# A change to a kernel

A Trainium2 kernel in raw Bass. Each change is traced through the code before it is run; then its result is given, and at the end why.

## The inputs

From the reference program:

~~~python
D_MODEL = 1024
BATCH = 1
SEQ = 256
DEPTH = 2
GRID_W = 64
CTX_LEN = 256
EPS = 1e-6
ROPE_BASE = 10000.0
QBLK = 128
HEAD_DIM = 64
SWA_HEADS = 4
SWA_KV_HEADS = 2
WINDOW = 128
DIFF_HEADS = 4
DIFF_QK_DIM = 32
DIFF_V_DIM = 64
MLA_HEADS = 4
MLA_Q_RANK = 192
MLA_KV_RANK = 128
MLA_NOPE = 64
MLA_ROPE = 32
MLA_V = 64
GDN_HEADS = 4
GDN_DK = 64
GDN_DV = 64
GDN_CONV = 5
GDN_CHUNK = 64
GDN_QKV = 2 * GDN_HEADS * GDN_DK + GDN_HEADS * GDN_DV
N_EXPERTS = 64
N_GROUPS = 8
TOPK_GROUPS = 4
TOP_K = 6
EXPERT_FF = 256
SHARED_FF = 256
ROUTED_SCALE = 2.5
MOE_BLOCK = 128
IN_SPLITS = (
    SWA_HEADS * HEAD_DIM,
    SWA_KV_HEADS * HEAD_DIM,
    SWA_KV_HEADS * HEAD_DIM,
    DIFF_HEADS * 2 * DIFF_QK_DIM,
    DIFF_HEADS * 2 * DIFF_QK_DIM,
    DIFF_HEADS * DIFF_V_DIM,
    MLA_Q_RANK,
    MLA_KV_RANK,
    MLA_ROPE,
    GDN_QKV,
    GDN_HEADS * GDN_DV,
    GDN_HEADS,
    GDN_HEADS,
    GDN_HEADS,
    GDN_HEADS,
)
IN_WIDTH = sum(IN_SPLITS)
~~~

The reference program's inputs, by name, type and shape:

~~~text
x: float32 [1, 256, 1024]
c: float32 [1, 1024]
ctx: float32 [1, 256, 1024]
c_ctx: float32 [1024]
w_ada: float32 [2, 1024, 6144]
b_ada: float32 [2, 6144]
norm1_g: float32 [2, 1024]
norm2_g: float32 [2, 1024]
w_in: float32 [2, 1024, 2672]
w_out: float32 [2, 1024, 1024]
swa_sinks: float32 [2, 4]
diff_lq1: float32 [2, 32]
diff_lk1: float32 [2, 32]
diff_lq2: float32 [2, 32]
diff_lk2: float32 [2, 32]
diff_norm_g: float32 [2, 64]
mla_q_norm_g: float32 [2, 192]
mla_kv_norm_g: float32 [2, 128]
mla_w_uq: float32 [2, 192, 384]
mla_w_ukv: float32 [2, 128, 512]
gdn_conv_w: float32 [2, 5, 768]
gdn_a_log_f: float32 [2, 4]
gdn_a_log_b: float32 [2, 4]
gdn_dt_bias_f: float32 [2, 4]
gdn_dt_bias_b: float32 [2, 4]
gdn_norm_g: float32 [2, 64]
moe_w_router: float32 [2, 1024, 64]
moe_bias: float32 [2, 64]
moe_w_gate: float32 [2, 64, 1024, 256]
moe_w_up: float32 [2, 64, 1024, 256]
moe_w_down: float32 [2, 64, 256, 1024]
shared_w_gate: float32 [2, 1024, 256]
shared_w_up: float32 [2, 1024, 256]
shared_w_down: float32 [2, 256, 1024]
final_norm_g: float32 [1024]
~~~

## The kernel

This version passes the check below. Parts that the changes do not touch are left out, as marked.

~~~python
from contextlib import ExitStack
import math
import numpy as np
import concourse.bass as bass
from concourse import mybir
from concourse.alu_op_type import AluOpType as ALU
ACT = mybir.ActivationFunctionType
AX = mybir.AxisListType
F32 = mybir.dt.float32
I32 = mybir.dt.int32
P = 128
D, KD = 1024, 1024 // P
SEQ = 256
T, NT, NLAT = 512, 4, 2
DEPTH = 2
IN_W = 2672
EPS = 1e-6
NE, TOPK, NG, TOPG = 64, 6, 8, 4
FF = 256
RING = 3
SLOT = KD * 768
# ... lines 22 to 28 stand in the diff
    whole = [(r,) for r in range(FIXED, full)]
    pairs = [(full + j, full + n + j) for j in range(n)]
# ... lines 31 to 37 stand in the diff
    return moe_units(l)[u][0]
SLOTS = 4
def loads_of(l):
    first, n = [], 0
# ... lines 42 to 96 left out
class Steps:
# ... lines 98 to 107 left out
    def done(self, engine, step, layer, *at, by=1):
        name = self.name(engine, step, layer)
        self.count[name] = self.count.get(name, 0) + by
        key = (engine, step, layer, *at)
        assert key not in self.seen, key
        self.seen[key] = self.count[name]
        return self.sem(name), by
    def after(self, engine, step, layer, *at):
        name = self.name(engine, step, layer)
        value = self.known[(engine, step, layer, *at)] if self.known else 1
# ... lines 118 to 127 stand in the diff
SLOT_OF, TURN_OF, BEFORE = {}, {}, {}
# ... lines 129 to 135 left out
def build(nc, io, out, known):
    with ExitStack() as ctx:
        st = Steps(nc, ctx, known)
        done, after = st.done, st.after
        def sb(name, n, parts=P, dt=F32):
            return ctx.enter_context(nc.sbuf_tensor(name, [parts, n], dt))
        h2_rows = nc.dram_tensor('h2_rows', (T, D), F32).ap()
        y_rows = nc.dram_tensor('y_rows', (CODES, D), F32).ap()
        cst = sb('cst', NC)
        ring = sb('ring', RING * SLOT)
        x_t = sb('x_t', KD * T)
        h_t = sb('h_t', KD * T)
        rows = [sb(f'rows{l}', P) for l in range(DEPTH)]
# ... lines 149 to 156 left out
        ARENA = 21296
        arena = sb('arena', ARENA)
        bank = [ctx.enter_context(nc.psum_tensor(f'bank{b}', [P, 512], F32)) for b in range(8)]
        def C(name):
            return cst[:, CO[name][0]:CO[name][1]]
        def area(at, *dims, parts=P, dt=None):
            n = int(np.prod(dims))
            assert at + n <= ARENA, (at, n)
            v = arena[0:parts, at:at + n]
            if dt is not None:
                v = v.bitcast(dt)
            if len(dims) == 2:
                v = v.rearrange("p (a b) -> p a b", b=dims[1])
            if len(dims) == 3:
                v = v.rearrange("p (a b c) -> p a b c", b=dims[1], c=dims[2])
            return v, at + n
        ident, ones = C('ident'), C('ones')
        xT = x_t[:].rearrange("p (c t) -> p c t", t=T)
        hT = h_t[:].rearrange("p (c t) -> p c t", t=T)
# ... lines 176 to 180 left out
        DZ, at = area(0, NT, 272)
        GP, at_gdn = area(at, 6, 520)
        x_rows, _ = area(at_gdn, NT, D)
        AV, at = area(at_gdn, NT, 128)
        BV, at = area(at, NT, 256)
        QMT, at_pa = area(at, 4, T, parts=96)
        CC, _ = area(at, NT, 352)
# ... lines 188 to 190 left out
        QM, _ = area(at_pa, NT, 384)
        PX3, _ = area(at_pa, 3, 512)
        PB, at_qa = area(at_pb, NT, 512)
        KMT, _ = area(at_pb, 4, T, parts=96)
# ... lines 195 to 200 stand in the diff
        DSQ, t_at = area(at_qa, NT * 4, 64)
        DS2, t_at = area(t_at, NT * 4, 64)
        DKT, at = area(at, 2, T)
        CQT0, _ = area(at, 512)
# ... lines 205 to 211 stand in the diff
        PXT, _ = area(at_kf, 4, 512)
        SM, at = area(at, 512)
        NEGM, at = area(at, NT, 16)
        SUMS, at = area(at, NT, 16)
        RINV, at = area(at, NT, 16)
        ESINK, at = area(at, NT, 4)
        SST, at = area(at, NT, 4)
        GT, _ = area(NT * 272, NT, 768)
        CV = ring[:, 2 * SLOT:2 * SLOT + 6 * T].rearrange("p (c t) -> p c t", t=T)
        at = at_gdn + 6 * T
        GQ, at = area(at, NT, 512, parts=64)
        GK, at = area(at, NT, 512, parts=64)
        GA, at = area(at, NT, 8)
        GG, at = area(at, NT, 8)
        GB, at = area(at, NT, 8)
        GC, at = area(at, NT, 8)
        GN, at = area(at, NT, 8)
        GW, at_w = area(at, NT * 8)
        QSQ, _ = area(at_w, NT * 8, 64)
        GSQ, _ = area(at_w, NT * 4, 64)
# ... lines 232 to 245 left out
        YT, _ = area(at_gdn, KD, T)
        rstd2_s, at = area(0, T)
        rstd2_t, at = area(at, T)
        LG, at = area(at, NT, 64)
        CH, at = area(at, NT, 64)
        TOP8, at = area(at, NT * 8, 8)
        GSC, at = area(at, NT, 8)
        GT8, at = area(at, NT, 8)
        GIX, at = area(at, NT, 8, dt=I32)
        GIF, at = area(at, NT, 8)
        GMK, at = area(at, NT, 8)
        OHG, at = area(at, NT * 4, 8)
        E8, at = area(at, NT, 8)
        EIX, at = area(at, NT, 8, dt=I32)
        EIF, at = area(at, NT, 8)
        OH, at = area(at, NT * 6, 64)
        OH2, at = area(at, NT * 6, 64)
        WK, at = area(at, NT, 6)
        WS, at = area(at, NT)
        VC, at = area(at, NT, 64)
        VT, at = (arena[0:NE, at:at + T], at + T)
        LST, at = (arena[0:NE, at:at + T], at + T)
        LEFT, at = area(at, 1)
        COLS = NE * (T // CAP + 1)
        KEYS, at = area(at, NE, parts=NE)
        PERM, at = area(at, NE, parts=NE)
        RANKC, at = area(at, 8, parts=NE)
        MASK, at = area(at, NT, NE)
        EID, at = area(at, NE, parts=1, dt=I32)
        CODI, at = (arena[:, at:at + COLS].bitcast(I32), at + COLS)
        TOKI, at = (arena[:, at:at + COLS].bitcast(I32), at + COLS)
# ... lines 277 to 286 stand in the diff
        hhT, at = area(at, 2, FF)
        extra_at = ARENA - SLOT
        assert at <= extra_at, (at, extra_at)
        yy = h_t[:, 0:3 * D].rearrange("p (a b) -> p a b", b=D)
# ... lines 291 to 297 stand in the diff
            return st.sem(f'slot{SLOT_OF[l, kind, j]}_loaded'), 48 * (TURN_OF[l, kind, j] + 1)
# ... lines 299 to 305 left out
        def expert_views(v):
            gu = v[:, 0:2 * KD * FF].rearrange("p (g k n) -> p g k n", g=2, n=FF)
            return gu, v[:, 2 * KD * FF:].rearrange("p (c n) -> p c n", n=D)
        MOD = [(0, j) for j in range(3)] + LATE
        def rows_engine(t):
# ... lines 311 to 316 stand in the diff
            return NLAT if latent(l) else NT
# ... lines 318 to 354 left out
        def _(sp):
            def load_chunk(l, kind, j):
                before = BEFORE[l, kind, j]
                if kind == 'router':
                    sp.wait_ge(*after('DVE', 'gdn.end', l))
                elif before:
                    sp.wait_ge(*freed(*before))
                elif l > 0:
                    sp.wait_ge(m_sem(l - 1, 'down_done'), len(moe_units(l - 1)))
                v, s = chunk(l, kind, j), st.sem(f'slot{SLOT_OF[l, kind, j]}_loaded')
                def put(dst, src):
                    sp.dma_start(dst, src).then_inc(s, 16)
                def by_rows(dst, src):
                    for k0, k1 in ((0, 3), (3, 6), (6, 8)):
                        put(dst[:, k0:k1], src[:, k0:k1])
                if kind == 'ada':
                    by_rows(kview(v, 768), io['w_ada'][l].rearrange("(k p) n -> p k n", p=P)[:, :, 768 * j:768 * j + 768])
                if kind == 'in':
                    src = io['w_in'][l].rearrange("(k p) n -> p k n", p=P)
                    a, b, more = WIN[j]
                    if more:
                        dst = kview(v[:, 0:KD * 368], 368)
                        put(dst[:, :, 0:b - a], src[:, :, a:b])
                        for k in (0, 4):
                            put(dst[:, k:k + 4, b - a:368], src[:, k:k + 4, more[0]:more[1]])
                    else:
                        by_rows(kview(v, 768), src[:, :, a:b])
                if kind == 'mla':
                    for q in range(2):
                        put(v[0:96, 384 * q:384 * q + 384], io['mla_w_uq'][l, 96 * q:96 * q + 96, :])
                    put(v[:, 768:1280], io['mla_w_ukv'][l])
                if kind == 'out':
                    by_rows(kview(v[:, 0:KD * 512], 512), io['w_out'][l].rearrange("(k p) n -> p k n", p=P)[:, :, 512 * j:512 * j + 512])
                if kind == 'router':
                    by_rows(kview(v[:, 0:KD * NE], NE), io['moe_w_router'][l].rearrange("(k p) n -> p k n", p=P))
                if kind == 'shared':
                    gu, dn = expert_views(v)
                    put(gu[:, 0], io['shared_w_gate'][l].rearrange("(k p) n -> p k n", p=P))
                    put(gu[:, 1], io['shared_w_up'][l].rearrange("(k p) n -> p k n", p=P))
                    put(dn, io['shared_w_down'][l].rearrange("(k p) n -> p k n", p=P))
# ... lines 395 to 397 left out
                                     'router': ('rt.logits', l, tiles(l) - 1), 'shared': ('sh.down', l, KD - 1)}[kind])
            def load_expert(l, e, n, gu_sem, dn_sem):
                gu, dn = expert_views(expert_slot(l, n))
# ... lines 401 to 405 left out
            def load_unit(l, u):
                unit, n0 = moe_units(l)[u], loads_of(l)[u]
                rows = [io[k][l] for k in ('moe_w_gate', 'moe_w_up', 'moe_w_down')]
                at_e = []
                for m, r in enumerate(unit):
                    n = n0 + m
                    if r < FIXED:
                        at_e.append([w[r] for w in rows])
                    else:
                        e = sp.value_load(EID[0:1, r:r + 1], min_val=0, max_val=NE - 1)
                        at_e.append([w[bass.ds(e, 1)].rearrange("o a b -> (o a) b") for w in rows])
                    gu, _ = expert_views(expert_slot(l, n))
                    if n >= SLOTS:
                        sp.wait_ge(m_sem(l, 'up_done'), unit_of(l, n - SLOTS) + 1)
                    elif n > 0:
                        sp.wait_ge(*freed(l, *EXPERT_AFTER[n]))
                    else:
                        sp.wait_ge(*after('DVE', 'gdn.end', l))
                    for g in range(2):
                        sp.dma_start(gu[:, g], at_e[m][g].rearrange("(p k) n -> p k n", k=KD)).then_inc(st.sem(f'gu{n % SLOTS}_loaded'), 16)
                for m, r in enumerate(unit):
                    n = n0 + m
                    _, dn = expert_views(expert_slot(l, n))
                    if n >= SLOTS:
                        sp.wait_ge(m_sem(l, 'down_done'), unit_of(l, n - SLOTS) + 1)
                    sp.dma_start(dn, at_e[m][2].rearrange("(p k) n -> p k n", k=2)).then_inc(st.sem(f'dn{n % SLOTS}_loaded'), 16)
            sp.dma_start(cst[:], io['cst']).then_inc(*done('DMA', 'cst.all', 0, by=16))
# ... lines 433 to 439 stand in the diff
                row(0, 48, r8(io['b_ada'][l]))
                row(48, 8, r8(io['norm1_g'][l]))
                row(56, 8, r8(io['norm2_g'][l]))
                row(64, 8, r8(io['final_norm_g']))
# ... lines 444 to 453 stand in the diff
                             'gdn_a_log_f', 'gdn_a_log_b', 'gdn_dt_bias_f', 'gdn_dt_bias_b'):
                    src = io[name][l:l + 1, :]
                    n = src.shape[1]
                    sp.dma_start(bc[l][:, q:q + n], io[name][l].partition_broadcast(P)
# ... lines 458 to 471 stand in the diff
                with sp.If(sp.value_load(flags[0:1, l:l + 1], min_val=0, max_val=NE * CODES) > 0):
                    with sp.Fori(0, NE) as e:
                        sp.wait_ge(m_sem(l, 'down_done'), rounds * e + n_units)
                        load_expert(l, e, 0, m_sem(l, 'more_loaded'), m_sem(l, 'more_loaded'))
                    sp.wait_ge(m_sem(l, 'down_done'), NE * rounds + n_units)
# ... lines 477 to 534 left out
        TR = ([(lambda i, h=h: PA[:, i, P * h:P * h + P], QAT[:, h], P, 64 ** -0.5)
# ... lines 536 to 541 left out
        TM = ([(lambda i, h=h: QM[:, i, 96 * h:96 * h + 96], QMT[:, h], 96, 96 ** -0.5) for h in range(4)]
# ... lines 543 to 567 left out
        def _(pe):
            def mm(o, a, b, first=True, last=True):
                return pe.matmul(o, a, b, start=first, stop=last)
            def tr(o, a):
                return pe.transpose(o, a, ident[0:a.shape[0], 0:a.shape[0]])
            def wait(*step):
                pe.wait_ge(*after(*step))
            def squares_sum(l, norm, n):
                for c in range(KD):
                    wait('ACT', norm + '.sq', l, c)
                    last = mm(bank[6][:, 0:n], ones, hT[:, c, 0:n], c == 0, c == KD - 1)
                last.then_inc(*done('PE', norm + '.sum', l))
# ... lines 580 to 587 left out
            def turn_modulation(t):
                lw, j = MOD[t]
# ... lines 590 to 604 left out
            for l in range(DEPTH):
                n_tok = P * tiles(l)
# ... lines 607 to 610 left out
                if l == 0:
                    for j in range(3):
# ... lines 613 to 621 stand in the diff
                def late_modulation(u):
                    if l == 0 and u % 2 == 0:
                        k = u // 2
                        if k >= 1:
                            wait('ACT', 'mod.rows', *LATE[k - 1])
# ... lines 627 to 733 left out
                wait('DVE', 'att.y', l, tiles(l) - 1, 1)
# ... lines 735 to 831 left out
                for i in range(tiles(l)):
                    for half in range(2):
                        if i >= 1:
                            wait('DVE' if half == 0 else 'ACT', 'rt.rows', l, i - 1, half)
                        for c in range(4):
                            last = tr(bank[2 + half][:, P * c:P * c + P], hT[:, 4 * half + c, P * i:P * i + P])
                        last.then_inc(*done('PE', 'rt.rows', l, i, half))
# ... lines 839 to 849 stand in the diff
                last.then_inc(*done('PE', 'rt.vt', l))
                wait('DVE', 'rt.mask', l)
                wait('ACT', 'rt.sig', l)
                for i in range(tiles(l)):
                    mm(bank[0][0:NE, 0:NE], ones[:, 0:NE], MASK[:, i, :], i == 0, i == tiles(l) - 1)
# ... lines 855 to 871 stand in the diff
                mm(bank[1][:, 0:full], LST[:, 0:CAP], PERM[:, 0:full])
# ... lines 873 to 880 stand in the diff
                    pe.wait_ge(m_sem(l, 'xgT_act'), u)
# ... lines 882 to 886 left out
                def up(u, r, unit, n0):
# ... lines 888 to 902 left out
                def down(u, r, unit, n0):
# ... lines 904 to 917 left out
                units, first_load = moe_units(l), loads_of(l)
                n_units = len(units)
                pe.wait_ge(m_sem(l, 'xg_loaded0'), 16)
# ... lines 921 to 926 stand in the diff
                for u in range(1, n_units + 1):
                    if u < n_units:
                        up(u, u % 2, units[u], first_load[u])
# ... lines 930 to 937 left out
                with pe.If(pe.value_load(flags[0:1, l:l + 1], min_val=0, max_val=NE * CODES) > 0):
# ... lines 939 to 942 left out
                    with pe.Fori(0, NE) as e:
                        for k in range(more):
# ... lines 945 to 949 left out
                            gu, _ = expert_views(expert_slot(l, 0))
# ... lines 951 to 963 left out
                wait('DVE', 'comb.x', l, tiles(l) - 1, KD - 1)
# ... lines 965 to 972 left out
        def _(dve):
            def wait(*step):
                dve.wait_ge(*after(*step))
            def copy_out(k, dst, src, factor=1.0):
                if factor == 1.0:
                    return dve.tensor_copy(dst, src)
                return dve.tensor_scalar(dst, src, factor, None, ALU.mult)
            def tt(o, a, b, op=ALU.mult):
                return dve.tensor_tensor(o, a, b, op)
            def stt(o, a, s, b, op0=ALU.mult, op1=ALU.mult):
                return dve.scalar_tensor_tensor(out=o, in0=a, scalar=s, in1=b, op0=op0, op1=op1)
            def bcast(v, *shape):
                return v.unsqueeze(len(v.shape)).broadcast_to(tuple(shape))
# ... lines 986 to 1011 left out
            dve.tensor_copy(cols[0][:], bank[0][:, 0:118]).then_inc(*done('DVE', 'start.cols', 0, 0))
            for c in range(1, KD, 2):
                wait('PE', 'start.x', 0, c)
                dve.tensor_copy(xT[:, c], bank[(c + 1) % 8][:]).then_inc(*done('DVE', 'start.x', 0, c))
            for l in range(DEPTH):
# ... lines 1017 to 1048 left out
                dve.tensor_scalar(b[:, 320:384], b[:, 320:384], 1.0 - lam_init, None, ALU.mult).then_inc(*done('DVE', 'lam.gain', l))
# ... lines 1050 to 1077 left out
                    dve.tensor_copy(cols[1][:], bank[6][:, 384:502]).then_inc(*done('DVE', 'start.cols', 0, 1))
# ... lines 1079 to 1140 left out
                            dve.tensor_reduce(NEGM[:, i, m:m + 1], src, AX.X, ALU.max, negate=True).then_inc(*done('DVE', 'att.max', l, u))
# ... lines 1142 to 1149 left out
                                dve.tensor_reduce(RINV[:, i, m:m + 1], src, AX.X, ALU.max).then_inc(*done('DVE', 'att.rowmax', l, u))
# ... lines 1151 to 1159 left out
                        dve.tensor_copy(PXT[:, u % 4, 0:n], bank[4 + u % 2][:, 0:n]).then_inc(*done('DVE', 'att.pt', l, u))
# ... lines 1161 to 1200 left out
                dve.tensor_reduce(GNS[:, 0:4 * nt], DSQ[:, 0:4 * nt, :], AX.X, ALU.add).then_inc(*done('DVE', 'dif.ss', l))
# ... lines 1202 to 1211 left out
                tt(GA, ga, per_tile(b[:, 652:660]), ALU.add).then_inc(*done('DVE', 'gate.a', l))
                wait('DVE', 'gate.a', l)
                dve.tensor_scalar(GN, GA, -1.0, None, ALU.mult).then_inc(*done('DVE', 'gate.n', l))
# ... lines 1215 to 1217 left out
                dve.tensor_scalar(GB, GB, 1.0, None, ALU.add).then_inc(*done('DVE', 'gate.b1', l))
# ... lines 1219 to 1223 left out
                stt(GG, GA, -1.0, per_tile(NEXP)).then_inc(*done('DVE', 'gate.g', l))
                wait('DVE', 'gate.beta', l)
                dve.tensor_scalar(GN, GB, -1.0, None, ALU.mult).then_inc(*done('DVE', 'gate.nb', l))
                for n in range(1, 8, 2):
                    wait('PE', 'gt.unit', l, n)
                    dve.tensor_copy(GT[:, n // 2, 512:768], bank[n][:, 0:256]).then_inc(*done('DVE', 'gt.out', l, n))
                wait('ACT', 'qk.sq', l)
                dve.tensor_reduce(GW, QSQ, AX.X, ALU.add).then_inc(*done('DVE', 'qk.ss', l))
# ... lines 1232 to 1235 left out
                dve.tensor_scalar(gw3[:, :, 0:4], gw3[:, :, 0:4], 64 ** -0.5, None, ALU.mult).then_inc(*done('DVE', 'qk.qscale', l))
# ... lines 1237 to 1241 left out
                    dve.tensor_copy(GK[:, n // 2, :], bank[n][0:64, :]).then_inc(*done('DVE', 'gq.out', l, n))
                wait('PE', 'gc.unit', l)
                dve.tensor_copy(GC, bank[0][:, 0:32].rearrange("p (i n) -> p i n", n=8)).then_inc(*done('DVE', 'gc.out', l))
# ... lines 1245 to 1325 left out
                dve.tensor_reduce(GNS[:, 0:4 * nt], GSQ[:, 0:4 * nt, :], AX.X, ALU.add).then_inc(*done('DVE', 'gout.ss', l))
# ... lines 1327 to 1338 left out
                    dve.tensor_copy(YT[:, c, 0:n_tok], bank[c % 4][:, 0:n_tok]).then_inc(*done('DVE', 'yt.out', l, c))
# ... lines 1340 to 1347 left out
                for c in range(KD):
                    for g in streams:
                        q = slice(SEQ * g, SEQ * g + SEQ)
# ... lines 1351 to 1359 stand in the diff
                wait('DVE', 'rt.choice', l)
# ... lines 1361 to 1365 left out
                tt(GSC[:, 0:nt], TOP8[:, 0:8 * nt, 0].rearrange("p (i g) -> p i g", g=8), TOP8[:, 0:8 * nt, 1].rearrange("p (i g) -> p i g", g=8),
                   ALU.add).then_inc(*done('DVE', 'rt.group', l))
# ... lines 1368 to 1376 left out
                dve.tensor_copy(GIF[:, 0:nt], GIX[:, 0:nt]).then_inc(*done('DVE', 'rt.gfloat', l))
# ... lines 1378 to 1387 left out
                dve.tensor_scalar(GMK[:, 0:nt], GMK[:, 0:nt], -1.0, 1e30, ALU.add, ALU.mult).then_inc(*done('DVE', 'rt.gbig', l))
# ... lines 1389 to 1400 left out
                dve.tensor_copy(EIF[:, 0:nt], EIX[:, 0:nt]).then_inc(*done('DVE', 'rt.efloat', l))
# ... lines 1402 to 1407 left out
                tt(OH2[:, 0:6 * nt], OH[:, 0:6 * nt], bcast(C('codes')[:, 0:6 * nt], P, 6 * nt, NE)).then_inc(*done('DVE', 'rt.coded', l))
                wait('DVE', 'rt.coded', l)
                for i in range(nt):
                    last = dve.tensor_reduce(VC[:, i, :], OH2[:, 6 * i:6 * i + 6, :].rearrange("p k e -> p e k"), AX.X, ALU.add)
# ... lines 1412 to 1428 stand in the diff
                wait('PE', 'rt.counts', l)
                stt(KEYS, bank[0][0:NE, 0:NE], float(NE), C('order')[0:NE], ALU.mult, ALU.add)
                stt(RANKC[:, 0:1], bank[0][0:NE, NE:NE + 1], float(NE), C('order_col')[0:NE], ALU.mult, ALU.add)
                dve.tensor_copy(RANKC[:, 1:2], bank[0][0:NE, NE:NE + 1]).then_inc(*done('DVE', 'rt.keys', l))
                wait('DVE', 'rt.keys', l)
                dve.tensor_scalar(KEYS, KEYS, RANKC[:, 0:1], None, ALU.is_gt).then_inc(*done('DVE', 'rt.above', l))
                wait('DVE', 'rt.above', l)
                dve.tensor_reduce(RANKC[:, 2:3], KEYS, AX.X, ALU.add).then_inc(*done('DVE', 'rt.rank', l))
# ... lines 1437 to 1441 left out
                stt(RANKC[:, 4:5], RANKC[:, 1:2], -float(HALF), RANKC[:, 3:4], ALU.add, ALU.add).then_inc(*done('DVE', 'rt.over', l))
                wait('DVE', 'rt.over', l)
# ... lines 1444 to 1465 stand in the diff
                dve.tensor_scalar(CODI[:, 0:n_units], bank[1][:, 0:n_units], -1.0, float(CODES), ALU.mult, ALU.add
# ... lines 1467 to 1472 stand in the diff
                def inner(e, r):
# ... lines 1474 to 1525 left out
                dve.tensor_copy(HR[:, i, 0:512], bank[2 * i][:]).then_inc(*done('DVE', 'fin.rows', 0, i, 0))
        @block.scalar
        def _(act):
            def wait(*step):
                act.wait_ge(*after(*step))
            def copy_out(dst, src, factor=1.0):
                return act.activation(dst, src, ACT.Copy, scale=factor)
# ... lines 1533 to 1547 left out
            for l in range(DEPTH):
# ... lines 1549 to 1716 left out
                for c in range(KD):
                    wait('DVE', 'out.x', l, c, 0)
                    func(hT[:, c, 0:n_tok], xT[:, c, 0:n_tok], ACT.Square).then_inc(*done('ACT', 'norm2.sq', l, c))
                root(l, 'norm2', n_tok, rstd2_s)
                for c in range(KD):
                    for g in streams:
                        wait('DVE', 'norm2.scale', l, c, g)
                        q = slice(SEQ * g, SEQ * g + SEQ)
                        last = func(hT[:, c, q], hT[:, c, q], ACT.Identity, bias=md[:, 24 + c, g:g + 1])
                    last.then_inc(*done('ACT', 'norm2.bias', l, c))
                wait('PE', 'rt.logits', l, nt - 1)
# ... lines 1728 to 1744 stand in the diff
                    copy_out(xgT[:, r, 512:1024], bank[1][:]).then_inc(m_sem(l, 'xgT_act'), 1)
# ... lines 1746 to 1748 left out
                def out_half(e, r, sent):
# ... lines 1750 to 1752 left out
                    copy_out(yy[:, r, 512:1024], bank[5][:]).then_inc(m_sem(l, 'yy_act'), 1)
# ... lines 1754 to 1787 left out
            def wait(*step):
                pool.wait_ge(*after(*step))
            def tt(o, a, b, op=ALU.mult):
                return pool.tensor_tensor(o, a, b, op)
# ... lines 1792 to 1851 left out
                wait('DMA', 'h2row0.out', l, tiles(l) - 2)
                wait('DMA', 'h2row1.out', l, tiles(l) - 1)
# ... lines 1854 to 1907 left out
def program(nc, arrays, known):
    io = {n: nc.dram_tensor('in_' + n, a.shape, F32, kind="ExternalInput").ap() for n, a in arrays.items()}
# ... lines 1910 to 1921 left out
~~~

## The check

Each version is built for the chip and then run in the instruction-level simulator with its race detector on. The run must end, and the outputs must be finite and agree with the reference within bounds. A version can fail by a data race, a semaphore race, a deadlock, NaN or inf, wrong values, a read of memory that it has not written, or a refusal by the build. The simulator fills memory that was never written with NaN and refuses most reads of bytes that still belong to an earlier tile.

## Change 1, to the kernel above

~~~diff
--- before.py
+++ after.py
@@ -22,7 +22,7 @@
 CAP = P
 HALF = CAP // 2
 CODES = 8 * T
-FIXED = 4
+FIXED = 0
 FULL = (24, 8)
 def moe_units(l):
     n, full = (NE - FULL[l]) // 2, FULL[l]
@@ -31,7 +31,7 @@
     units, i = [(r,) for r in range(FIXED)], 0
     for j, pair in enumerate(pairs):
         upto = len(whole) * (j + 1) // n
-        units += whole[i:upto] + [pair]
+        units += [pair] + whole[i:upto]
         i = upto
     return units
 def unit_column(l, u):
@@ -118,10 +118,10 @@
         return self.sem(name), value
 LATE = [(0, j) for j in range(3, 8)] + [(1, j) for j in range(8)]
 def ring_chunks():
-    late = [(l, 'ada', j, 2) for l, j in LATE]
-    first = ([(0, 'ada', j, j) for j in range(3)] + [(0, 'in', 0, 0)] + late[:1] + [(0, 'in', 1, 1)] + late[1:5] + [(0, 'in', 2, 0)]
-             + late[5:9] + [(0, 'in', 3, 1)] + late[9:] + [(0, 'mla', 0, 0), (0, 'out', 0, 1), (0, 'out', 1, 0), (0, 'router', 0, 2),
-                                                          (0, 'shared', 0, 1)])
+    late = [(l, 'ada', j, 3 - k % 2) for k, (l, j) in enumerate(LATE)]
+    first = ([(0, 'ada', j, j) for j in range(3)] + late[:1] + [(0, 'in', 0, 0), (0, 'in', 1, 1)] + late[1:6] + [(0, 'in', 2, 0)]
+             + late[6:10] + [(0, 'in', 3, 1)] + late[10:12] + [(0, 'mla', 0, 0)] + late[12:]
+             + [(0, 'out', 0, 1), (0, 'out', 1, 0), (0, 'router', 0, 2), (0, 'shared', 0, 1)])
     second = [(1, 'in', 0, 0), (1, 'in', 1, 1), (1, 'in', 2, 2), (1, 'in', 3, 0), (1, 'mla', 0, 1), (1, 'out', 0, 0), (1, 'out', 1, 1),
               (1, 'router', 0, 2), (1, 'shared', 0, 0)]
     return [first, second]
@@ -195,6 +195,7 @@
         DD, _ = area(at_pb, NT, 8, 64)
         QAT, at = area(at_qa, 2, T)
         KAT, at = area(at, T)
+        RW, _ = area(at + T, 2, 768)
         DQT, at = area(at, 2, T)
         tA, t_at = area(at_qa, 1024)
         tB, t_at = area(t_at, 1024)
@@ -205,7 +206,6 @@
         PX = [PX3[:, q] for q in range(3)] + [area(at + 512, 512)[0]]
         CQT, at = area(at, 2, T, parts=96)
         CKT, at = area(at, T)
-        RW, _ = area(at, 2, 768)
         KV, at = area(at, NT, 512)
         at_kf = at
         KF, at = area(at_kf, NT * 4, 96)
@@ -277,10 +277,10 @@
         cix, at = (arena[:, at:at + 3].bitcast(I32), at + 3)
         tix, at = (arena[:, at:at + 3].bitcast(I32), at + 3)
         at_sh = at
-        HR, _ = area(at, NT // 2, D)
+        HR, _ = area(at_sh, NT, D)
         xg, at = area(at, 3, D)
-        SH1, _ = area(at, 2, T)
-        SH2, _ = area(at + 2 * T, 2, T)
+        SH1, _ = area(at + 2 * T, 2, T)
+        SH2, _ = area(at + 4 * T, 2, T)
         xgT, at = area(at, 2, D)
         sg, at = area(at, 2, FF)
         hh, at = area(at, 2, FF)
@@ -291,7 +291,7 @@
         YR, at = area(at_sh, 12, D)
         YC, at = area(at, D)
         def slot(q):
-            return ring[:, q * SLOT:(q + 1) * SLOT]
+            return ring[:, q * SLOT:(q + 1) * SLOT] if q < RING else arena[:, extra_at:extra_at + SLOT]
         def chunk(l, kind, j=0):
             return slot(SLOT_OF[l, kind, j])
         def loaded(l, kind, j=0):
@@ -311,6 +311,8 @@
             return 'DVE' if t < 3 else 'ACT'
         def mod_views(l):
             return mod[l][:].rearrange("p (m g) -> p m g", g=2), amp[l][:].rearrange("p (n c g) -> p n c g", n=2, g=2)
+        def down_bank(m):
+            return 2 + m % 6
         def latent(l):
             return l == DEPTH - 1
         def tiles(l):
@@ -433,7 +435,7 @@
             for s, name in enumerate(('x', 'ctx')):
                 sp.dma_start(x_rows[:, 2 * s:2 * s + 2, :], io[name][0].rearrange("(i p) n -> p i n", p=P)
                              ).then_inc(*done('DMA', 'x.rows', 0, s, by=16))
-            for l in range(DEPTH):
+            def load_rows(l):
                 def row(dst, n, src):
                     sp.dma_start(rows[l][dst:dst + n, :], src).then_inc(*done('DMA', 'rows.all', l, dst, by=16))
                 r8 = lambda v: v.rearrange("(k p) -> k p", p=P)
@@ -444,10 +446,7 @@
                 row(72, 8, r8(io['c'][0]))
                 row(80, 8, r8(io['c_ctx']))
                 row(88, 30, io['gdn_conv_w'][l].rearrange("a (k p) -> (a k) p", p=P))
-                if l == 0:
-                    for j in range(3):
-                        load_chunk(0, 'ada', j)
-            for l in range(DEPTH):
+            def load_vectors(l):
                 q = 0
                 for name in ('mla_q_norm_g', 'mla_kv_norm_g', 'diff_norm_g', 'gdn_norm_g', 'swa_sinks', 'moe_bias',
                              'diff_lq1', 'diff_lq2', 'diff_lk1', 'diff_lk2',
@@ -458,14 +457,19 @@
                                  ).then_inc(*done('DMA', 'bc.all', l, name, by=16))
                     q += n
                 assert q == BCW
+            load_rows(0)
+            for j in range(3):
+                load_chunk(0, 'ada', j)
             for l in range(DEPTH):
                 for lw, kind, j, _ in ring_chunks()[l][3 if l == 0 else 0:]:
-                    if kind == 'shared':
-                        load_unit(l, 0)
                     load_chunk(lw, kind, j)
-                for u in range(1, len(moe_units(l))):
-                    if u == FIXED:
-                        sp.wait_ge(*after('DVE', 'rt.ids', l))
+                    if (lw, kind, j) == (0, 'in', 1):
+                        load_vectors(0)
+                        load_rows(1)
+                    if (lw, kind, j) == (0, 'in', 2):
+                        load_vectors(1)
+                sp.wait_ge(*after('DVE', 'rt.ids', l))
+                for u in range(len(moe_units(l))):
                     load_unit(l, u)
                 n_units, rounds = len(moe_units(l)), len(more_starts(l))
                 sp.wait_ge(*after('DVE', 'rt.flag', l))
@@ -613,9 +617,10 @@
                         if j >= 2:
                             wait('DVE', 'mod.rows', 0, j - 2)
                         modulate(0, j, 2 + 2 * (j % 2))
+                        if j == 1:
+                            squares_sum(0, 'norm1', T)
                         if j >= 1:
                             turn_modulation(j - 1)
-                    squares_sum(0, 'norm1', T)
                     turn_modulation(2)
                 else:
                     squares_sum(l, 'norm1', T)
@@ -839,11 +844,16 @@
                 pe.wait_ge(*loaded(l, 'shared'))
                 gu, dn = expert_views(chunk(l, 'shared'))
                 wait('DVE', 'out.x', l, KD - 1, 0)
-                for f in range(2):
-                    for g in range(2):
-                        for k in range(KD):
-                            last = mm(bank[4 + 2 * f + g][:, 0:n_tok], gu[:, g, k, P * f:P * f + P], hT[:, k, 0:n_tok], k == 0, k == KD - 1)
-                        last.then_inc(*done('PE', 'sh.up', l, f, g))
+                def shared_up(f, g):
+                    for k in range(KD):
+                        last = mm(bank[4 + 2 * f + g][:, 0:n_tok], gu[:, g, k, P * f:P * f + P], hT[:, k, 0:n_tok], k == 0, k == KD - 1)
+                    last.then_inc(*done('PE', 'sh.up', l, f, g))
+                def shared_down(m):
+                    for c in range(2):
+                        last = mm(bank[down_bank(m)][:, 0:n_tok], dn[:, c, P * m:P * m + P], SH2[:, c, 0:n_tok], c == 0, c == 1)
+                    last.then_inc(*done('PE', 'sh.down', l, m))
+                shared_up(0, 0)
+                shared_up(0, 1)
                 wait('DVE', 'rt.vc', l)
                 for i in range(tiles(l)):
                     last = tr(bank[1][0:NE, P * i:P * i + P], VC[:, i, :])
@@ -855,17 +865,16 @@
                 for i in range(tiles(l)):
                     last = mm(bank[0][0:NE, NE:NE + 1], MASK[:, i, :], ones[:, 0:1], i == 0, i == tiles(l) - 1)
                 last.then_inc(*done('PE', 'rt.counts', l))
+                shared_up(1, 0)
                 wait('DVE', 'rt.perm', l)
                 mm(bank[0][0:1, 0:NE], C('index')[0:NE], PERM).then_inc(*done('PE', 'rt.ids', l))
+                shared_up(1, 1)
                 wait('DVE', 'sh.act', l, 1)
+                wait('ACT', 'sh.silu', l, 1)
                 wait('ACT', 'rt.rows', l, tiles(l) - 1, 1)
                 wait('DVE', 'rt.rows', l, tiles(l) - 1, 0)
-                for m in range(KD):
-                    if m >= 2:
-                        wait('DVE', 'sh.x', l, m - 2, 0)
-                    for c in range(2):
-                        last = mm(bank[2 + m % 2][:, 0:n_tok], dn[:, c, P * m:P * m + P], SH2[:, c, 0:n_tok], c == 0, c == 1)
-                    last.then_inc(*done('PE', 'sh.down', l, m))
+                for m in range(6):
+                    shared_down(m)
                 wait('DVE', 'rt.list', l, CAP // 8 - 1)
                 wait('DVE', 'rt.left', l)
                 full, n_pairs = FULL[l], (NE - FULL[l]) // 2
@@ -873,8 +882,10 @@
                 mm(bank[1][0:HALF, full:full + n_pairs], LST[:, 0:HALF], PERM[:, full:full + n_pairs])
                 mm(bank[1][HALF:P, full:full + n_pairs], LST[:, 0:HALF], PERM[:, full + n_pairs:NE])
                 mm(bank[0][:, NE:NE + 1], ones[0:NE, :], LEFT[0:NE]).then_inc(*done('PE', 'rt.slots', l))
+                for m in range(6, KD):
+                    wait('DVE', 'sh.x', l, m - 6, 0)
+                    shared_down(m)
                 wait('DVE', 'rt.code', l)
-                wait('DVE', 'sh.x', l, KD - 1, 0)
                 def gather_turn(u, r, at_r, landed):
                     pe.wait_ge(m_sem(l, f'xg_loaded{r}'), landed)
                     pe.wait_ge(m_sem(l, 'xgT_dve'), u)
@@ -921,6 +932,7 @@
                 for c in range(KD):
                     last = tr(bank[c // 4][:, P * (c % 4):P * (c % 4) + P], xg[:, 0, c::KD])
                 last.then_inc(m_sem(l, 'xg_turned'), 1)
+                wait('DVE', 'sh.x', l, 5, 0)
                 up(0, 0, units[0], 0)
                 gather_turn(1, 1, 1, 16)
                 inner_turn(0, 0)
@@ -1351,9 +1363,7 @@
                         stt(hT[:, c, q], xT[:, c, q], am[:, 1, c, g:g + 1], rstd2_t[:, q]).then_inc(*done('DVE', 'norm2.scale', l, c, g))
                 for i in range(nt):
                     wait('PE', 'rt.rows', l, i, 0)
-                    if i >= 2:
-                        wait('DMA', f'h2row{i % 2}.out', l, i - 2)
-                    dve.tensor_copy(HR[:, i % 2, 0:512], bank[2][:]).then_inc(*done('DVE', 'rt.rows', l, i, 0))
+                    dve.tensor_copy(HR[:, i, 0:512], bank[2][:]).then_inc(*done('DVE', 'rt.rows', l, i, 0))
                 lg, ch = LG[:, 0:nt], CH[:, 0:nt]
                 wait('ACT', 'rt.sig', l)
                 tt(ch, lg, b[:, 452:516].unsqueeze(1).broadcast_to((P, nt, NE)), ALU.add).then_inc(*done('DVE', 'rt.choice', l))
@@ -1412,17 +1422,6 @@
                 last.then_inc(*done('DVE', 'rt.vc', l))
                 wait('DVE', 'rt.vc', l)
                 dve.tensor_scalar(MASK[:, 0:nt], VC[:, 0:nt], 0.0, None, ALU.is_gt).then_inc(*done('DVE', 'rt.mask', l))
-                for i in range(nt):
-                    last = tt(OH2[:, 6 * i:6 * i + 6, :], OH[:, 6 * i:6 * i + 6, :], LG[:, i, :].unsqueeze(1).broadcast_to((P, TOPK, NE)))
-                last.then_inc(*done('DVE', 'rt.wprod', l))
-                wait('DVE', 'rt.wprod', l)
-                dve.tensor_reduce(WK[:, 0:nt].rearrange("p i k -> p (i k)"), OH2[:, 0:6 * nt], AX.X, ALU.add).then_inc(*done('DVE', 'rt.w', l))
-                wait('DVE', 'rt.w', l)
-                dve.tensor_reduce(WS[:, 0:nt], WK[:, 0:nt], AX.X, ALU.add).then_inc(*done('DVE', 'rt.wsum', l))
-                wait('DVE', 'rt.wsum', l)
-                dve.reciprocal(WS[:, 0:nt], WS[:, 0:nt]).then_inc(*done('DVE', 'rt.winv', l))
-                wait('DVE', 'rt.winv', l)
-                stt(WK[:, 0:nt], WK[:, 0:nt], 2.5, bcast(WS[:, 0:nt], P, nt, TOPK)).then_inc(*done('DVE', 'rt.wts', l))
                 wait('PE', 'rt.vt', l)
                 dve.tensor_copy(VT[:, 0:n_tok], bank[1][0:NE, 0:n_tok]).then_inc(*done('DVE', 'rt.vtout', l))
                 wait('DVE', 'rt.vtout', l)
@@ -1444,22 +1443,26 @@
                 dve.tensor_scalar(LEFT[0:NE], RANKC[:, 4:5], 0.0, None, ALU.max).then_inc(*done('DVE', 'rt.left', l))
                 wait('PE', 'rt.ids', l)
                 dve.tensor_copy(EID, bank[0][0:1, 0:NE]).then_inc(*done('DVE', 'rt.ids', l))
-                for f in range(2):
+                def shared_act(f):
                     wait('ACT', 'sh.silu', l, f)
                     wait('PE', 'sh.up', l, f, 1)
                     tt(SH2[:, f, 0:n_tok], SH1[:, f, 0:n_tok], bank[5 + 2 * f][:, 0:n_tok]).then_inc(*done('DVE', 'sh.act', l, f))
+                def shared_add(m):
+                    wait('PE', 'sh.down', l, m)
+                    for g in reversed(streams):
+                        q = slice(SEQ * g, SEQ * g + SEQ)
+                        stt(xT[:, m, q], bank[down_bank(m)][:, q], md[:, 40 + m, g:g + 1], xT[:, m, q], ALU.mult, ALU.add
+                            ).then_inc(*done('DVE', 'sh.x', l, m, g))
                 for r in range(CAP // 8):
                     if r > 0:
                         wait('DVE', 'rt.drop', l, r - 1)
                     dve.max(LST[:, 8 * r:8 * r + 8], VT[:, 0:n_tok]).then_inc(*done('DVE', 'rt.list', l, r))
                     wait('DVE', 'rt.list', l, r)
                     dve.match_replace(VT[:, 0:n_tok], LST[:, 8 * r:8 * r + 8], VT[:, 0:n_tok], 0.0).then_inc(*done('DVE', 'rt.drop', l, r))
-                for m in range(KD):
-                    wait('PE', 'sh.down', l, m)
-                    for g in reversed(streams):
-                        q = slice(SEQ * g, SEQ * g + SEQ)
-                        stt(xT[:, m, q], bank[2 + m % 2][:, q], md[:, 40 + m, g:g + 1], xT[:, m, q], ALU.mult, ALU.add
-                            ).then_inc(*done('DVE', 'sh.x', l, m, g))
+                    if r in (4, 9):
+                        shared_act((4, 9).index(r))
+                    if r in (13, 14):
+                        shared_add(r - 13)
                 wait('PE', 'rt.slots', l)
                 dve.tensor_copy(flags[:, l:l + 1], bank[0][:, NE:NE + 1]).then_inc(*done('DVE', 'rt.flag', l))
                 n_units = len(moe_units(l))
@@ -1467,6 +1470,19 @@
                                   ).then_inc(*done('DVE', 'rt.code', l))
                 wait('DVE', 'rt.code', l)
                 dve.tensor_scalar(TOKI[:, 0:n_units], CODI[:, 0:n_units], 3, None, ALU.logical_shift_right).then_inc(*done('DVE', 'rt.tok', l))
+                for m in (6, 7, 2, 3, 4, 5):
+                    shared_add(m)
+                for i in range(nt):
+                    last = tt(OH2[:, 6 * i:6 * i + 6, :], OH[:, 6 * i:6 * i + 6, :], LG[:, i, :].unsqueeze(1).broadcast_to((P, TOPK, NE)))
+                last.then_inc(*done('DVE', 'rt.wprod', l))
+                wait('DVE', 'rt.wprod', l)
+                dve.tensor_reduce(WK[:, 0:nt].rearrange("p i k -> p (i k)"), OH2[:, 0:6 * nt], AX.X, ALU.add).then_inc(*done('DVE', 'rt.w', l))
+                wait('DVE', 'rt.w', l)
+                dve.tensor_reduce(WS[:, 0:nt], WK[:, 0:nt], AX.X, ALU.add).then_inc(*done('DVE', 'rt.wsum', l))
+                wait('DVE', 'rt.wsum', l)
+                dve.reciprocal(WS[:, 0:nt], WS[:, 0:nt]).then_inc(*done('DVE', 'rt.winv', l))
+                wait('DVE', 'rt.winv', l)
+                stt(WK[:, 0:nt], WK[:, 0:nt], 2.5, bcast(WS[:, 0:nt], P, nt, TOPK)).then_inc(*done('DVE', 'rt.wts', l))
                 def rows_half(e, r):
                     dve.wait_ge(m_sem(l, 'xg_turned'), e + 1)
                     dve.tensor_copy(xgT[:, r, 0:512], bank[0][:]).then_inc(m_sem(l, 'xgT_dve'), 1)
@@ -1728,17 +1744,12 @@
                 func(LG[:, 0:nt], bank[0][:, 0:NE * nt].rearrange("p (i e) -> p i e", e=NE), ACT.Sigmoid).then_inc(*done('ACT', 'rt.sig', l))
                 for i in range(nt):
                     wait('PE', 'rt.rows', l, i, 1)
-                    if i >= 2:
-                        wait('DMA', f'h2row{i % 2}.out', l, i - 2)
-                    copy_out(HR[:, i % 2, 512:1024], bank[3][:]).then_inc(*done('ACT', 'rt.rows', l, i, 1))
+                    copy_out(HR[:, i, 512:1024], bank[3][:]).then_inc(*done('ACT', 'rt.rows', l, i, 1))
                     wait('ACT', 'rt.rows', l, i, 1)
                     wait('DVE', 'rt.rows', l, i, 0)
-                    act.dma_start(h2_rows[P * i:P * i + P, :], HR[:, i % 2, :]).then_inc(*done('DMA', f'h2row{i % 2}.out', l, i, by=16))
+                    act.dma_start(h2_rows[P * i:P * i + P, :], HR[:, i, :]).then_inc(*done('DMA', f'h2row{i % 2}.out', l, i, by=16))
                 for f in range(2):
                     wait('PE', 'sh.up', l, f, 0)
-                    if f == 0:
-                        wait('DMA', 'h2row0.out', l, nt - 2)
-                        wait('DMA', 'h2row1.out', l, nt - 1)
                     func(SH1[:, f, 0:n_tok], bank[4 + 2 * f][:, 0:n_tok], ACT.Silu).then_inc(*done('ACT', 'sh.silu', l, f))
                 def rows_half(e, r):
                     act.wait_ge(m_sem(l, 'xg_turned'), e + 1)
~~~

### Trace

1. Hunks in order.
   - `FIXED` goes to 0 and `moe_units` puts each pair before its whole units.
   - `ring_chunks` gives late `ada` chunks slots 3 and 2 in turn and reorders the loads.
   - `RW` moves within the arena.
   - `HR` grows to `NT` rows; `SH1` and `SH2` shift by 2T floats.
   - `slot(q)` gains slot 3 in the arena; `down_bank(m)` is 2 + m % 6.
   - SP splits out `load_rows` and `load_vectors`, and loads all experts after `rt.ids`.
   - PE moves `squares_sum(0, ...)`, splits the shared up and down matmuls and alters their waits.
   - DVE moves the weight block after `rt.tok` and threads shared work through the list loop.
   - ACT and DVE drop the `h2row` waits.

2. Units. Layer 0 has n = (64-24)//2 = 20 pairs and 24 whole units, 44 in all; before it was 4 + 20 + 20 = 44. The first trips are j=0: (24,44), then `whole[0:1]` = (0,); j=1: (25,45), then (1,). Every rank occurs once. `unit_column` gives the pair's first rank, 24, which is the column written by `bank[1][0:HALF, full:full + n_pairs]`. Could SP read `EID` unwritten, now that unit 0 takes `value_load`? `sp.wait_ge(*after('DVE', 'rt.ids', l))` stands before the loop and `EID` is copied under that name. Whether constant `order` depends on `FIXED` is left out.

3. Ring loads. Late k takes slot 3 - k%2: 0→3, 1→2, 2→3, 12→3. Can the new order block SP? Before, in 2 followed late 4, which needed late 3 freed in slot 2. Now in 2 follows late 5, which also needs late 3 freed. In 3 follows late 9, needing late 7; before, late 8 needed late 7. Late 12 needs late 10, which is earlier than the old need for late 11. Each load needs no later event than it did, so the SP queue has no new cycle here. Semaphore `slot3_loaded` takes three DMAs of 16, matching `48 * (TURN + 1)`.

4. Slot 3 in the arena. `extra_at` = 21296 - 6144 = 15152. Its first load has no earlier holder; `x_rows` lies at 4208 to 8304, so it is clear. Does `RW` meet the slot? DZ 1088 and GP 3120 give `at_gdn` = 4208; AV, BV and QMT give `at_pa` = 7792. If PA is 384 wide, `at_pb` = 9328, `at_qa` = 11376, KAT ends at 12912, and `RW` is 13424 to 14960. That is above `tB` (11376 + 2048 = 13424) and below 15152. The old place, after CKT, would have been inside slot 3.

5. `RW` now lies over `DQT[:, 1]` and `DKT`, and slot 3 over `CQT0`'s tail, KV and the softmax scratch. Is a late modulation still live when these are written? The late loads interleave with the in-projection loads, and late 12 is used at u = 24. The calls of `late_modulation` and the writers of `DQT` are left out. The visible load order forces late 3 and late 7 to be consumed before in 2 and in 3 can load, which puts these two in the projection phase, ahead of attention. No printed line shows an overlap.

6. Vectors and rows. `load_vectors(0)` follows late 0 (no holder), in 0 (after ada 0) and in 1 (after ada 1). Could DVE wait for `bc.all` while SP waits for DVE? `modulate(0, 0)` and `modulate(0, 1)` lack the `mod.rows` wait, which starts at `if j >= 2`, so both slots free without it. Rows of layer 1 feed `cols[1]` from `bank[6][:, 384:502]`. The layer-0 sum writes bank 6 columns 0 to 511, so that transpose has to come after it. Its line is left out.

7. `squares_sum` after `modulate(0, 1)`: modulate uses banks 2,3 and 4,5; the sum uses bank 6. It waits only for ACT `norm1.sq`. `turn_modulation(2)` was already after the sum; turns 0 and 1 now follow it too, and their bank is left out.

8. Arena at the router. Adding the views from 0 gives `at_sh` = 7659. HR is 7659 to 11755, SH1 11755 to 12779, SH2 12779 to 13803, and `hhT` ends at 14315, below 15152. HR row 3 lies under `xgT[:, 0]`, SH1 under `xgT[:, 1]`, SH2 under `sg` and `hh`. Is HR row 3 still being read by its DMA when `xgT` is written? Pool waits for `h2row0.out` at nt-2 and `h2row1.out` at nt-1, and PE turns `xg` only after `xg_loaded0`, so `xgT` follows. SH1 is last read for `sh.act` 1, which PE awaits. SH2 is read by `sh.down`, all ahead of `up(0)` on PE. SH1 no longer meets HR, so the removed ACT waits guarded nothing else.

9. Semaphore `h2row0.out` now has i=0 and i=2 in flight together. The Trainium skill's DMA page warns that two DMAs sharing a semaphore can satisfy a partial wait. Here the surviving waits are for i = nt-2 and nt-1, the full total of each semaphore (32 in layer 0, 16 more or alone in layer 1). Only both complete DMAs reach that.

10. Shared matmuls. Down m=0..5 uses banks 2 to 7, m=6 bank 2, m=7 bank 3. Banks 4 and 6 are read by `sh.silu`, 5 and 7 by `sh.act`; PE waits for both at f=1, and ACT and DVE are FIFO. Banks 2 and 3 wait for the last `rt.rows`. m=6 waits for `sh.x` 0,0, and `reversed(streams)` makes g=0 the last read. The PSUM rule of one engine per bank and quadrant is therefore met.

11. Cycle test. DVE r=4 needs `sh.up` 0,1; r=9 needs `sh.up` 1,1, which PE issues after `rt.perm`, ahead of the DVE loop. PE down 0 needs r=9. DVE r=13 and 14 need down 0 and 1, and `rt.slots` needs r=15. Down 6 and 7 need `sh.x` 0 and 1, already made. The DVE order 6,7,2,3,4,5 ends at 5, so `wait('DVE', 'sh.x', l, 5, 0)` covers every bank before `up(0)`. The gather's transposes use banks 0 and 1, guarded by `rt.code`.

12. The moved weight block. `OH2` is reread only after `rt.vc`; OH, LG and WK have their own space and no printed line writes over them in between. Each step keeps its own wait, and xgT copies follow on the same engine.

13. Weighing: nothing printed fails. The riskiest access is the modulation data in slot 3 and `RW` over attention buffers; the SP order ties late 3 and late 7 to the projections, and the calling lines are unseen. HR row 3 under `xgT` is closed by Pool's two `h2row` waits. The forecast is a pass.

Verdict before the run: it passes the check (chance of passing: 82 in 100).

### Result

The version passed the check. It also gave the right result on a Trainium2 chip.

## Why change 1 passed

A near version deadlocked:

~~~text
DeadlockException: Deadlock detected!
simulate(): machine quiescent with 11 timeline(s) still parked — deadlock:
  Core 0: DVE waits for SP, SP waits for PE, PE waits for ACT, ACT waits for DVE.
  The program has branches, so an instruction said to be still to come may never run.
  Core 0: DVE is stuck at I-12038 (TensorTensor, kernel.py:986): DMA_bc_0 (Sem108) is 0 and must be >= 224. SP I-94 (DMACopy, kernel.py:454) would add 16, but comes 3 instructions after I-91, where SP is stuck; 13 more instructions would add to it.
[cut]
~~~

From that version to this one (the hunks that bear on the fault; 14 others are left out):

~~~diff
--- before.py
+++ after.py
@@ -461,14 +463,12 @@
             for l in range(DEPTH):
                 for lw, kind, j, _ in ring_chunks()[l][3 if l == 0 else 0:]:
-                    if kind == 'shared':
-                        load_unit(l, 0)
                     load_chunk(lw, kind, j)
-                    if l == 0 and (lw, j) == LATE[3] and kind == 'ada':
+                    if (lw, kind, j) == (0, 'in', 1):
                         load_vectors(0)
                         load_rows(1)
+                    if (lw, kind, j) == (0, 'in', 2):
                         load_vectors(1)
-                for u in range(1, len(moe_units(l))):
-                    if u == FIXED:
-                        sp.wait_ge(*after('DVE', 'rt.ids', l))
+                sp.wait_ge(*after('DVE', 'rt.ids', l))
+                for u in range(len(moe_units(l))):
                     load_unit(l, u)
                 n_units, rounds = len(moe_units(l)), len(more_starts(l))
~~~

The riskiest place is where SP issues the per-layer vectors. The kernel's own code decides: SP waits in order, so a copy queued behind a blocked load is not issued.

Here `if (lw, kind, j) == (0, 'in', 1):` calls `load_vectors(0)` after late 0 (slot 3, no earlier holder), `in` 0 (slot 0, after ada 0) and `in` 1 (slot 1, after ada 1). `modulate(0, 0)` and `modulate(0, 1)` come before the `if j >= 2` wait, so those slots free without the vectors.

The near version called it after `LATE[3]`. Its ring order is not printed; in this version late 3 takes slot 2 from late 1. `late_modulation` holds each later chunk behind `wait('ACT', 'mod.rows', *LATE[k - 1])`. The message gives the cycle: DVE waits for SP, SP for PE, PE for ACT, ACT for DVE. `DMA_bc_0` is 0 and must reach 224, which is 14 vectors at 16 each. I-94 plus 13 more would add them. I-91, three instructions earlier, is likely the first of late 3's three copies, held until the earlier chunk in its slot is freed (late 1, if the slots are as in this version). Which DVE instruction ACT waits for is not printed. The chip run of this version was right; the near version on a chip is not run.

The trace in hindsight. Step 6 decided it: it asks whether DVE could wait for `bc.all` while SP waits for DVE, and closes that with the loads ahead of `load_vectors(0)`. The near run confirms it.

Step 3 does not establish "Each load needs no later event than it did": late 12 now stands behind `mla`, which takes slot 0 from `in` 2, whereas `late[9:]` used to precede `mla`. The step leaves this new need out, and no printed line shows whether `in` 2 is freed before late 11, the old need; the pass shows only that it does not deadlock. Step 8 is false in "SH1 no longer meets HR": the old HR was 7659 to 9707 and the old SH1 began at 10731, so they never met.

Steps 4, 5 and 7 rested partly on left-out lines (PA's width, the `late_modulation` calls, the turn's bank); the pass settles those doubts for this version. The remaining recounted numbers hold.

To carry over. When loads are moved along one in-order issuing queue, list every slot wait ahead of each moved copy and check that none of them needs, through the other engines, the data that copy brings.
